# A change to a kernel

A Trainium2 kernel in raw Bass. Each change is traced through the code before it is run; then its result is given, and at the end why.

## The inputs

From the reference program:

~~~python
D_MODEL = 1024
BATCH = 1
SEQ = 256
DEPTH = 2
GRID_W = 64
CTX_LEN = 256
F32 = jnp.float32
EPS = 1e-6
HY_WIDTH = 256
POOL_WINDOWS = (2, 4, 8, 16)
POOL_WIDTH = 256
POOL_GROUP = POOL_WIDTH // len(POOL_WINDOWS)
MLA_HEADS = 8
QK_NOPE = 64
QK_ROPE = 32
V_DIM = 64
Q_LORA = 384
KV_LORA = 256
MLA_WIDTH = MLA_HEADS * V_DIM
D_MIX = HY_WIDTH + POOL_WIDTH + MLA_WIDTH
IN_WIDTH = 3 * HY_WIDTH + POOL_WIDTH + Q_LORA + KV_LORA + QK_ROPE
IN_SPLITS = (3 * HY_WIDTH,
             3 * HY_WIDTH + POOL_WIDTH,
             3 * HY_WIDTH + POOL_WIDTH + Q_LORA,
             3 * HY_WIDTH + POOL_WIDTH + Q_LORA + KV_LORA)
SM_SCALE = (QK_NOPE + QK_ROPE) ** -0.5
ROPE_THETA = 10000.0
Q_BLOCK = 128
SHORT_CONV = 3
FILT_EMB = 33
FILT_BANDS = (FILT_EMB - 1) // 2
FILT_HIDDEN = 64
DECAY_TARGET = 1e-2
FAST_DECAY_PCT = 0.3
SLOW_DECAY_PCT = 1.5
D_FF = 2816
N_EXPERTS = 8
TOP_K = 2
EXPERT_FF = 2816
N_DENSE = (DEPTH + 1) // 2
N_MOE = DEPTH // 2
~~~

The reference program's inputs, by name, type and shape:

~~~text
x: float32 [1, 256, 1024]
c: float32 [1, 1024]
ctx: float32 [1, 256, 1024]
c_ctx: float32 [1024]
norm1_g: float32 [2, 1024]
norm2_g: float32 [2, 1024]
w_ada: float32 [2, 1024, 6144]
b_ada: float32 [2, 6144]
w_in: float32 [2, 1024, 1696]
hy_short_w: float32 [2, 3, 768]
hy_short_b: float32 [2, 768]
filt_w1: float32 [2, 33, 64]
filt_b1: float32 [2, 64]
filt_freq1: float32 [2, 64]
filt_w2: float32 [2, 64, 64]
filt_b2: float32 [2, 64]
filt_freq2: float32 [2, 64]
filt_w3: float32 [2, 64, 512]
hy_bias: float32 [2, 256]
pool_w: float32 [2, 4, 64, 64]
pool_scale: float32 [2, 256]
q_norm_g: float32 [2, 384]
w_uq: float32 [2, 384, 768]
kv_norm_g: float32 [2, 256]
w_ukv: float32 [2, 256, 1024]
w_out: float32 [2, 1024, 1024]
ffn_wg: float32 [1, 1024, 2816]
ffn_wu: float32 [1, 1024, 2816]
ffn_wd: float32 [1, 2816, 1024]
moe_router: float32 [1, 1024, 8]
moe_wg: float32 [1, 8, 1024, 2816]
moe_wu: float32 [1, 8, 1024, 2816]
moe_wd: float32 [1, 8, 2816, 1024]
final_g: float32 [1024]
~~~

## The kernel

This version passes the check below. Parts that the changes do not touch are left out, as marked.

~~~python
import math
from contextlib import ExitStack
import concourse.bass as bass
import numpy as np
from concourse import mybir
F32 = mybir.dt.float32
F32R = mybir.dt.float32r
U32 = mybir.dt.uint32
I32 = mybir.dt.int32
ALU = mybir.AluOpType
ACT = mybir.ActivationFunctionType
AX = mybir.AxisListType
P = 128
D = 1024
L = 256
DEPTH = 2
# ... lines 17 to 29 left out
EPS = 1e-6
FF = 2816
NE = 8
FC = FF // 256
# ... lines 34 to 36 left out
RING = 3
FIRST_RING = 5
BEFORE = 4
XRING = 2 * RING
SLOTS = NE + 4
COLS = SLOTS
# ... lines 43 to 45 left out
LAST = (NE, NE + 2, NE + 4)
KEPT = NE - 1
# ... lines 48 to 54 left out
NPAR = _at
# ... lines 56 to 74 left out
def stream_plan():
    plan = [("ada", 0, i) for i in range(2 * BEFORE - 2)]
# ... lines 77 to 105 left out
def build(nc, io, table):
    with ExitStack() as ctx:
        def sb(name, shape, dt=F32):
            return ctx.enter_context(nc.sbuf_tensor(name, shape, dt))
# ... lines 110 to 118 left out
        rows = sb("rows", [P, 512])
        cpad = sb("cpad", [P, KD, 32])
        par = sb("par", [P, DEPTH, NPAR])
# ... lines 122 to 128 left out
        small = sb("small", [P, 256])
# ... lines 130 to 142 left out
        pick = sb("pick", [P, 2, 256], F32R)
# ... lines 144 to 146 left out
        y_lo = sb("y_lo", [P, D], F32R)
        y_hi = sb("y_hi", [P, D], F32R)
        pickT = sb("pickT", [P, 2, 256], F32R)
        PS = ctx.enter_context(nc.psum_tensor("PS", [P, 8, 512], F32))
        def sem(name):
            return ctx.enter_context(nc.semaphore(name))
        pe_done, act_done, dve_done = sem("pe_done"), sem("act_done"), sem("dve_done")
        raw_full = [sem(f"raw_full{i}") for i in range(FIRST_RING)]
        loaded = {"wide condition": (sem("wide_condition_loaded"), 16), "condition": (sem("condition_loaded"), 32), "start": (sem("start_loaded"), 64), "x": (sem("x_loaded"), 64), "route": (sem("route_tables_loaded"), 64),
                "stored": (sem("stored"), 32)}
        for l in range(DEPTH):
            loaded[f"hy {l}"] = (sem(f"hyena_tables_loaded{l}"), 32)
            loaded[f"pool {l}"] = (sem(f"pool_tables_loaded{l}"), 32)
            loaded[f"kv {l}"] = (sem(f"key_value_weights_loaded{l}"), 16)
            loaded[f"q {l}"] = (sem(f"query_weights_loaded{l}"), 32)
        loaded["rope keys"] = (sem("rope_keys_loaded"), 16)
        x_hi, x_lo, x_used = sem("x_hi"), sem("x_lo"), sem("x_used")
        x_silu, x_h = sem("x_silu"), sem("x_h")
        x_turned, x_thi, x_tlo = sem("x_turned"), sem("x_turned_hi"), sem("x_turned_lo")
# ... lines 166 to 174 stand in the diff
        x_sq, x_root, x_inv, x_out = sem("x_squared"), sem("x_rooted"), sem("x_inverted"), sem("x_out")
        NGR = 3 * FC
        x_full = [sem(f"x_full{i}") for i in range(XRING)]
        def after(name):
            return table["count"].get(name, (None, 1))[1]
        def reader_of(job):
            return act_done if table["count"].get("read " + job, ("act", 1))[0] == "act" else dve_done
        def bank_of(job):
            return PS[:, table["bank"][job], :]
        def A(off, *shape):
            n = int(np.prod(shape))
            assert off + n <= NA
            v = arena[:, off:off + n]
            if len(shape) == 1:
                return v
            letters = "abcd"[:len(shape)]
            kw = {c: s for c, s in zip(letters[1:], shape[1:])}
            return v.rearrange(f"p ({' '.join(letters)}) -> p {' '.join(letters)}", **kw)
# ... lines 193 to 196 left out
        Xtok = A(0, 2, D)
# ... lines 198 to 226 left out
        crow = A(9216, 2, D)
        product = [A(0, D), A(8192, D)]
# ... lines 229 to 242 left out
        squares = A(4096, D)
        acc = A(5120, 2, D)
        gbf = A(7168, D)
        fdiag = A(8192, 8, P)
        rt = A(11264, 64)
        xg = A(9216, KD, 256)
        htmp = A(9216, 2, D)
# ... lines 250 to 255 stand in the diff
        logit_part = A(11416, 2, NE)
        best = A(11432, 2, NE)
# ... lines 258 to 263 left out
        comb_s, place_s, expert_f = A(11328, 2, COLS), A(11352, 2, COLS), A(11376, COLS)
        iota = A(16384, P)
        before = A(16512, P)
        fing = A(16640, D)
# ... lines 268 to 270 left out
        def x_raw(n):
            n = n % XRING
            return raw[:, n, :] if n < RING else more_raw[n - RING]
        plan = stream_plan()
        gindex = {}
        counts = {}
        for g, (kind, e, i) in enumerate(plan):
# ... lines 278 to 280 left out
        NG = len(plan)
        place, use, before_it, users = [], [], [], [[] for _ in range(FIRST_RING)]
# ... lines 283 to 314 left out
        def kept_rows(i):
            return kept[:, i % 2, :]
        def spread_bank(i, tt, n):
            return PS[:, (0 if tt and i in LAST else 6) + n, :]
# ... lines 319 to 347 left out
        def _(eng):
# ... lines 349 to 799 left out
            def gather(m, q):
                if q == 0:
                    eng.wait_ge(x_pick, m + 1)
                    if m >= NE // 2:
                        eng.wait_ge(x_pickTs, m - NE // 2 + 1)
# ... lines 805 to 812 left out
                for kk in range(2):
                    k = 2 * q + kk
                    for tt in range(2):
                        mm(o[:, kk, :], hT_hi[:, k, P * tt:P * tt + P], pick[:, tt, :], start=tt == 0, stop=False)
                        last = mm(o[:, kk, :], hT_lo[:, k, P * tt:P * tt + P], pick[:, tt, :], start=False, stop=tt == 1)
                last.then_inc(x_gather, 1)
            def turn_pick(m):
                eng.wait_ge(x_glo, 4 * m + 4)
                for par in range(2):
# ... lines 822 to 842 stand in the diff
                    eng.wait_ge(x_lo, NGR * i + j + 1)
                    return w_hi[:, x_slot(j), :], w_lo[:, x_slot(j), :]
                def gate_up(s, half):
# ... lines 846 to 848 left out
                    else:
                        eng.wait_ge(x_hi, NGR * i + 1)
# ... lines 851 to 858 stand in the diff
                            mm(PS[:, 0, :], x_hi_own[:, k, :], w_hi[:, x_slot(0), cs], start=k == 0, stop=False)
                            mm(PS[:, 0, :], x_lo_own[:, k, :], w_hi[:, x_slot(0), cs], start=False, stop=False)
                        lo = granule_of(0)[1]
                        for k in range(4):
                            last = mm(PS[:, 0, :], x_hi_own[:, k, :], lo[:, 512 * k:512 * k + 512], start=False, stop=False)
                    for k in range(4 if j else 0):
                        kk, cs = 4 * half + k, slice(512 * k, 512 * k + 512)
                        last = split3(PS[:, s % 2, :], x_hi_own[:, kk, :], x_lo_own[:, kk, :], hi[:, cs], lo[:, cs],
                                      kk == 0, kk == 7)
                    last.then_inc(x_used, 1)
                def turn_h(s):
# ... lines 870 to 872 left out
                    for f in range(2):
                        last = nc.tensor.transpose(PS[:, 2, P * f:P * f + P], hh[:, s % 2, P * f:P * f + P],
                                                   ident[:, :])
                    last.then_inc(x_turned, 1)
                def down(s, fs=(0, 1)):
                    j = fpos[("d", s, 0)]
                    hi, lo = granule_of(j)
                    eng.wait_ge(x_tlo, FC * i + s + 1)
# ... lines 881 to 887 stand in the diff
                            cs = slice(1024 * f + 512 * n, 1024 * f + 512 * n + 512)
                            last = split3(PS[:, 4 + n, :], f_hi[:, s % 2, a], f_lo[:, s % 2, a], hi[:, cs], lo[:, cs],
                                          s == 0 and f == 0, s == FC - 1 and f == 1)
                    if fs[-1]:
                        last.then_inc(x_used, 1)
                m = i // 2
                for s in range(FC):
# ... lines 895 to 904 left out
                        turn_h(s)
                        down(s - 1, (1,))
# ... lines 907 to 913 stand in the diff
                        turn_pick(m)
                    if i == 0 and s == 2:
# ... lines 916 to 923 stand in the diff
                expert_pass(i)
                expert_pass(i + 1)
                last_spread(i + 2)
            eng.wait_ge(*loaded["condition"])
            for l in range(DEPTH):
# ... lines 929 to 948 left out
                else:
# ... lines 950 to 963 left out
                    eng.wait_ge(dve_done, after("plan"))
# ... lines 965 to 970 left out
        def _(eng):
# ... lines 972 to 974 left out
            def upto(g):
                while split["next"] <= min(g, NG - 1):
# ... lines 977 to 984 left out
                    nc.scalar.copy(w_hi[:, slot[n], 0:w], raw_at(n)[:, 0:w]).then_inc(act_done, 1)
                    did(f"hi {n}")
            def condition():
# ... lines 988 to 991 left out
                nc.scalar.copy(cpad[:, :, 0:2], csil[:, :, :]).then_inc(act_done, 1)
# ... lines 993 to 1189 left out
            def attention(l, streams):
                heads, units, first = attention_plan(streams)
                done = 0
                def soften(u):
# ... lines 1194 to 1201 left out
                    for t in range(1 if s else 2):
                        q = slice(0, 512) if s else slice(256 * t, 256 * t + 256)
                        act(prob[:, u % 4, q], o[:, q], ACT.Exp, bias=small[:, 64 + c + t:65 + c + t],
                            accum_out=small[:, 128 + c + t:129 + c + t]).then_inc(act_done, 1)
# ... lines 1206 to 1238 left out
            def gates():
                for half in range(2):
                    eng.wait_ge(pe_done, after(f"gate {half}"))
                    nc.scalar.copy(gbf[:, 512 * half:512 * half + 512], bank_of(f"gate {half}")).then_inc(act_done, 1)
                    did("gb", f"read gate {half}")
            def root_table():
                act(small[:, 249:250], epsb[:, 0:1], ACT.Sqrt).then_inc(act_done, 1)
                did()
            def project_out(l, streams):
# ... lines 1248 to 1250 left out
                for k in range(KD):
                    if k >= 2 and k % 2 == 0:
                        upto(ahead(g, 2 + k // 2))
                    if l and k == 1:
                        eng.wait_ge(*loaded["route"])
                        nc.scalar.copy(rr[:, :, 0:NE], router).then_inc(act_done, 1)
# ... lines 1257 to 1260 left out
                    if l:
                        act(xg[:, k, :], XT[:, k, 256:512], ACT.Copy, scale=gsc[:, 1, 1, k, 1:2]).then_inc(act_done, 1)
                        eng.wait_ge(act_done, did(f"xg {k}"))
                        nc.scalar.copy(hT_hi[:, k, 0:256], xg[:, k, :]).then_inc(act_done, 1)
                        did(f"xghi {k}")
            def residual(tt):
                for half in range(2):
                    eng.wait_ge(pe_done, after(f"xTok {tt} {half}"))
                    nc.scalar.copy(Xtok[:, tt, 512 * half:512 * half + 512], bank_of(f"xTok {tt} {half}")).then_inc(act_done, 1)
# ... lines 1270 to 1275 left out
            def feed_forward():
                for b, (kind, s, half) in enumerate(order):
# ... lines 1278 to 1285 left out
                    if kind == "gu":
# ... lines 1287 to 1295 left out
                        nc.scalar.copy(h_hi[:, f % 4, :], hf[:, f % 2, :]).then_inc(act_done, 1)
# ... lines 1297 to 1301 left out
            def first_high(j):
                eng.wait_ge(pe_done, after(f"used {gindex[('out', 1, 1 + j, 0)]}"))
                eng.wait_ge(x_full[j], 16)
                nc.scalar.copy(w_hi[:, x_slot(j), :], x_raw(j)).then_inc(x_hi, 1)
            def gathered(m, q):
                eng.wait_ge(x_gather, 4 * m + q + 1)
# ... lines 1308 to 1320 stand in the diff
                    eng.wait_ge(rows_stored[i % 2], 16 * ((i - 1) // 2))
                for n in range(2):
                    nc.scalar.copy(kept_rows(i)[:, 512 * n:512 * n + 512], PS[:, 4 + n, :]).then_inc(x_kept, 1)
            def weigh_first(tt):
                eng.wait_ge(rows_back, 64)
                act(acc[:, tt, :], acc[:, tt, :], ACT.Copy, scale=small[:, 46 + tt:47 + tt]).then_inc(x_weighted, 1)
            def high(i, j):
                eng.wait_ge(x_used, NGR * i + j + 1 - RING)
                n = NGR * (i % 2) + j
                eng.wait_ge(x_full[n % XRING], 16 * (FC * (i // 2) + n // XRING + 1))
                nc.scalar.copy(w_hi[:, x_slot(j), :], x_raw(n)).then_inc(x_hi, 1)
            def expert_pass(i):
                def high_turned(s):
                    eng.wait_ge(x_turned, FC * i + s + 1)
                    if i or s > 1:
                        j = fpos[("d", s - 2, 0)] + 1 if s > 1 else 0
                        eng.wait_ge(x_used, NGR * i + j)
                    nc.scalar.copy(f_hi[:, s % 2, :], PS[:, 2, 0:256]).then_inc(x_thi, 1)
                if i:
                    for j in range(0 if i in LAST else 1, RING):
# ... lines 1341 to 1343 left out
                    elif i not in LAST:
                        save_y(i)
                for s in range(FC):
                    if s:
                        high_turned(s - 1)
                    if s + 1 < FC:
                        for j in range(fpos[("gu", s + 1, 0)] if s else RING, fpos[("gu", s + 1, 1)] + 1):
# ... lines 1351 to 1353 left out
                    eng.wait_ge(x_used, NGR * i + fpos[("gu", s, 1)] + 1)
                    act(sg[:, s % 2, :], PS[:, s % 2, 0:256], ACT.Silu).then_inc(x_silu, 1)
                    if s + 1 < FC:
                        high(i, fpos[("d", s, 0)])
                    else:
                        high_turned(s)
                        if i + 1 not in LAST:
                            high(i + 1, 0)
                    if i % 2 and i + 1 < NE and s in (3, 5, 7, 9):
# ... lines 1363 to 1370 stand in the diff
                        gates()
            def last_norm(i):
                save_y(i)
# ... lines 1374 to 1385 stand in the diff
                    gathered(i // 2, q)
                expert_pass(i)
                expert_pass(i + 1)
                last_norm(i + 2)
            epsb = small[:, 250:251]
            for l in range(DEPTH):
# ... lines 1392 to 1413 left out
                else:
# ... lines 1415 to 1426 left out
                    act(small[:, 249:250], epsb[:, 0:1], ACT.Silu).then_inc(act_done, 1)
# ... lines 1428 to 1431 left out
                    eng.wait_ge(dve_done, after("plan"))
# ... lines 1433 to 1438 left out
        def _(eng):
# ... lines 1440 to 1442 left out
            def upto(g):
                while split["next"] <= min(g, NG - 1):
# ... lines 1445 to 1452 left out
                    v.tensor_tensor(w_lo[:, slot[n], 0:w], raw_at(n)[:, 0:w],
                                         w_hi[:, slot[n], 0:w].bitcast(F32), ALU.subtract).then_inc(dve_done, 1)
# ... lines 1455 to 1867 left out
            over, cum, one = rt[:, 16:24], rt[:, 24:32], rt[:, 32:40]
            def choose():
                eng.wait_ge(act_done, after("std 1 2"))
                v.reciprocal(small[:, 2:4], small[:, 10:12]).then_inc(dve_done, 1)
# ... lines 1872 to 1874 left out
                for tt in range(2):
                    v.scalar_tensor_tensor(out=logit_part[:, tt, :], in0=os[tt][:, 0:NE],
                                           scalar=small[:, 2 + tt:3 + tt], in1=logit_shift,
                                           op0=ALU.mult, op1=ALU.add).then_inc(dve_done, 1)
                    did()
                eng.wait_ge(dve_done, did.count)
                for tt in range(2):
                    v.scalar_tensor_tensor(out=logit[:, tt, :], in0=os[tt][:, NE:2 * NE],
                                           scalar=small[:, 2 + tt:3 + tt], in1=logit_part[:, tt, :],
                                           op0=ALU.mult, op1=ALU.add).then_inc(dve_done, 1)
# ... lines 1885 to 1902 left out
                v.tensor_tensor(mask, pairs[:, :, 0, :], pairs[:, :, 1, :], ALU.add).then_inc(dve_done, 1)
                did("mask")
                v.tensor_tensor(small[:, 38:40], best[:, :, 1], best[:, :, 0], ALU.subtract).then_inc(dve_done, 1)
                did("dlogit")
            def token_rows(tt, half):
                eng.wait_ge(pe_done, after(f"xgT {tt} {half}"))
                eng.wait_ge(act_done, after("shift row"))
                two = lambda a: a.rearrange("p (a b) -> p a b", b=256)
                v.scalar_tensor_tensor(out=two(htmp[:, tt, 512 * half:512 * half + 512]),
                                       in0=two(bank_of(f"xgT {tt} {half}")), scalar=small[:, 2 + tt:3 + tt],
                                       in1=shift_row(half), op0=ALU.mult, op1=ALU.add).then_inc(dve_done, 1)
                did(f"ht {tt} {half}", f"read xgT {tt} {half}")
            def token_low(tt, half):
                eng.wait_ge(act_done, after(f"xhi {tt} {half}"))
                own = slice(4 * half, 4 * half + 4), slice(P * tt, P * tt + P)
                v.tensor_tensor(hT_lo[:, own[0], own[1]],
                                htmp[:, tt, 512 * half:512 * half + 512].rearrange("p (k c) -> p k c", c=P),
                                hT_hi[:, own[0], own[1]].bitcast(F32), ALU.subtract).then_inc(dve_done, 1)
                did(f"xlo {tt} {half}")
            def places():
# ... lines 1923 to 1925 left out
                v.scalar_tensor_tensor(out=where, in0=o[:, 0:2 * NE].rearrange("p (t e) -> p t e", e=NE), scalar=1.0,
                                       in1=mask, op0=ALU.add, op1=ALU.mult).then_inc(dve_done, 1)
                did()
                v.tensor_scalar(over, o[:, 16:24], float(P), None, ALU.is_gt).then_inc(dve_done, 1)
                did("read rank")
# ... lines 1931 to 1945 stand in the diff
                        eng.wait_ge(dve_done, did())
# ... lines 1947 to 1965 stand in the diff
                    for src, dst in ((iota8[:, :], expert_f[:, NE + x:NE + x + 1]),
                                     (place_s[:, 0, 0:NE], place_s[:, 0, NE + x:NE + x + 1]),
                                     (place_s[:, 1, 0:NE], place_s[:, 1, NE + x:NE + x + 1]),
                                     (comb[:, 0, :], comb_s[:, 0, NE + x:NE + x + 1]),
                                     (comb[:, 1, :], comb_s[:, 1, NE + x:NE + x + 1])):
# ... lines 1971 to 1977 stand in the diff
                    v.tensor_copy(expert_i[:, :], expert_f[0:1, :]).then_inc(dve_done, 1)
                    did()
                    for x in range(2):
                        v.tensor_scalar(rt[0:1, 40 + x:41 + x], cum[0:1, NE - 1:NE], 2 * x + 0.5, 2.0, ALU.is_gt,
                                        ALU.mult).then_inc(dve_done, 1)
# ... lines 1983 to 1993 stand in the diff
                                           op1=ALU.mult).then_inc(dve_done, 1)
                    eng.wait_ge(dve_done, did())
# ... lines 1996 to 2001 stand in the diff
                    v.tensor_scalar(row_f, row_f, float(EMPTY), None, ALU.add).then_inc(dve_done, 1)
                    eng.wait_ge(dve_done, did())
                    v.tensor_copy(idx8[:, 0, 0:4], row_f).then_inc(dve_done, 1)
                    did("row index")
            def choose_tokens(m):
# ... lines 2007 to 2010 left out
                for par in range(2):
                    for tt in range(2):
                        where = place_s[:, tt, 2 * m + par:2 * m + par + 1]
                        last = v.tensor_scalar(pick[:, tt, P * par:P * par + P], iota, where, None, ALU.is_equal)
                last.then_inc(x_pick, 1)
            def gathered(m, q):
                eng.wait_ge(x_ghi, 4 * m + q + 1)
# ... lines 2018 to 2027 stand in the diff
                                       in1=acc[:, tt, :], op0=ALU.mult, op1=ALU.add).then_inc(x_base, 1)
            def add_gate(tt):
                if tt == 0:
                    eng.wait_ge(act_done, after("gb"))
                eng.wait_ge(x_base, 1 + tt)
                v.tensor_tensor(acc[:, tt, :], acc[:, tt, :], gbf, ALU.mult).then_inc(x_base, 1)
            def add_residual(tt):
                if tt == 0:
                    eng.wait_ge(act_done, after("Xtok"))
# ... lines 2037 to 2061 stand in the diff
                last = v.tensor_tensor(w_lo[:, x_slot(j), q], x_raw(NGR * (i % 2) + j)[:, q],
                                       w_hi[:, x_slot(j), q].bitcast(F32), ALU.subtract)
                if halves[-1]:
                    last.then_inc(x_lo, 1)
            def expert_pass(i):
                def low_turned(s):
                    eng.wait_ge(x_thi, FC * i + s + 1)
                    v.tensor_tensor(f_lo[:, s % 2, :], PS[:, 2, 0:256], f_hi[:, s % 2, :].bitcast(F32),
                                    ALU.subtract).then_inc(x_tlo, 1)
                if i:
                    for j in range(0 if i in LAST else 1, RING):
                        low(i, j)
                    if i > NE and i not in LAST:
                        split_y(i)
# ... lines 2076 to 2081 stand in the diff
                    else:
                        low(i, fpos[("d", s, 0)], (0,))
                    eng.wait_ge(x_silu, FC * i + s + 1)
                    v.tensor_tensor(hh[:, s % 2, :], PS[:, s % 2, 256:512], sg[:, s % 2, :],
                                    ALU.mult).then_inc(x_h, 1)
# ... lines 2087 to 2105 stand in the diff
            def last_norm(i):
                split_y(i)
                f = (i - NE) // 2
# ... lines 2109 to 2118 stand in the diff
                for q in range(4):
                    gathered(i // 2, q)
# ... lines 2121 to 2123 left out
            for l in range(DEPTH):
# ... lines 2125 to 2140 left out
                else:
# ... lines 2142 to 2156 left out
                    eng.wait_ge(dve_done, after("plan"))
# ... lines 2158 to 2163 left out
        def _(eng):
            for j in range(4):
                eng.dma_start(XT[:, 2 * j:2 * j + 2, :], io["x"][:, 2 * j:2 * j + 2, :]).then_inc(loaded["x"][0], 16)
            for g, (kind, e, i) in enumerate(plan):
                w = width(kind)
                b = before_it[g]
                if b is not None and plan[b][0] == "ada":
                    eng.wait_ge(pe_done, after(f"used {b}"))
                elif b is not None and plan[b][0] == "dot":
# ... lines 2173 to 2176 left out
            def expert_stream(i, par, pair, expert):
                for j in range(NGR):
                    n = NGR * par + j
                    if i or j >= XRING:
                        eng.wait_ge(x_lo, NGR * i + j + 1 - XRING)
                    elif j < RING:
                        eng.wait_ge(dve_done, after(f"lo {users[j][-1]}"))
                    else:
                        eng.wait_ge(dve_done, after("projected 1"))
# ... lines 2186 to 2194 stand in the diff
            more = eng.value_load(second[0:1, 0:1], min_val=0, max_val=SLOTS - NE)
            def further(i):
# ... lines 2197 to 2199 left out
            with eng.If(more > 0):
                further(NE)
                with eng.If(more > 2):
                    further(NE + 2)
                    eng.wait_ge(x_out, 6)
                eng.wait_ge(x_out, 4)
            stored = loaded["stored"][0]
            for tt in range(2):
                eng.wait_ge(x_out, tt + 1)
                eng.dma_start(io["y"][P * tt:P * tt + P, :], acc[:, tt, :]).then_inc(stored, 16)
            eng.wait_ge(stored, 32)
        @blk.gpsimd
        def _(eng):
# ... lines 2213 to 2219 left out
            load("start", (par[:, :, :], io["par"]), (ident[:, :], io["ident"]), (ones[:, :], io["ones"]),
# ... lines 2221 to 2242 left out
            def token_low(tt):
                eng.wait_ge(act_done, after(f"xhi {tt} 0"))
                own = slice(P * tt, P * tt + P)
                nc.gpsimd.tensor_tensor(hT_lo[:, 0:4, own], htmp[:, tt, 0:512].rearrange("p (k c) -> p k c", c=P),
                                        hT_hi[:, 0:4, own].bitcast(F32), ALU.subtract).then_inc(x_first_low, 1)
            def row_of(n, tt):
                eng.indirect_dma_start(back[n][:, tt, :], None, io["rows"][:, :],
# ... lines 2250 to 2252 left out
                token_low(tt)
            nc.gpsimd.memset(nothing[0:2, :], 0.0).then_inc(x_empty, 1)
# ... lines 2255 to 2260 stand in the diff
                eng.wait_ge(rows_stored[n], 16 * ((KEPT + n) // 2))
            for tt in range(2):
# ... lines 2263 to 2265 left out
def lay(inputs):
    f = lambda n: np.asarray(inputs[n])
    c = np.ascontiguousarray
    io = {}
    io["x"] = c(np.concatenate([f("ctx")[0], f("x")[0]], axis=0).T.reshape(KD, P, 512).transpose(1, 0, 2))
    io["cvec"] = c(np.stack([f("c_ctx"), f("c")[0]], axis=-1).reshape(KD, P, 2).transpose(1, 0, 2))
    io["crow"] = c(np.broadcast_to(np.stack([f("c_ctx"), f("c")[0]]), (P, 2, D)))
    io["ada"] = c(f("w_ada")[:1, :, :5120].reshape(1, 2, 4, P, 10, 512).transpose(0, 4, 1, 3, 2, 5).reshape(1, 20, P, GRAN))
    dot = f("w_ada").transpose(0, 2, 1).reshape(DEPTH * 24, 2, P, D).transpose(0, 2, 1, 3).reshape(DEPTH * 24, P, GRAN)
# ... lines 2275 to 2281 left out
    def swiglu(wg, wu, wd):
# ... lines 2283 to 2286 left out
        d5 = wd.reshape(n, FC, 2, P, D)
        for i, (kind, s, half) in enumerate(ffn_order()):
# ... lines 2289 to 2306 left out
    par = np.zeros((P, DEPTH, NPAR), np.float32)
# ... lines 2308 to 2334 left out
    C, S = np.cos(ang), np.sin(ang)
# ... lines 2336 to 2340 left out
    tt = (t / (L - 1)).astype(np.float32)
# ... lines 2342 to 2375 left out
def kernel(**inputs):
# ... lines 2377 to 2380 left out
    for final in (False, True):
        nc = _bacc.Bacc("TRN2", target_bir_lowering=False, num_devices=1)
        io = {k: nc.dram_tensor(f"in_{k}", v.shape, F32, kind="ExternalInput").ap() for k, v in data.items()}
        io["y"] = nc.dram_tensor("out_y", (L, D), F32, kind="ExternalOutput").ap()
        io["rows"] = nc.dram_tensor("expert_rows", (KEPT * P + 1, D), F32, kind="Internal").ap()
# ... lines 2386 to 2389 left out
~~~

## The check

Each version is built for the chip and then run in the instruction-level simulator with its race detector on. The run must end, and the outputs must be finite and agree with the reference within bounds. A version can fail by a data race, a semaphore race, a deadlock, NaN or inf, wrong values, a read of memory that it has not written, or a refusal by the build. The simulator fills memory that was never written with NaN and refuses most reads of bytes that still belong to an earlier tile.

## Change 1, to the kernel above

~~~diff
--- before.py
+++ after.py
@@ -166,9 +166,9 @@
         x_pick, x_gather = sem("x_pick"), sem("x_gather")
         x_ghi, x_glo = sem("x_gathered_hi"), sem("x_gathered_lo")
         x_pickT, x_pickTs = sem("x_pickT"), sem("x_pickT_saved")
-        x_yhi, x_y, x_z, x_add = sem("x_y_high"), sem("x_y_split"), sem("x_spread"), sem("x_added")
+        x_yg, x_yhi, x_y, x_z = sem("x_y_gated"), sem("x_y_high"), sem("x_y_split"), sem("x_spread")
         x_first_low = sem("x_first_half_low")
-        x_base, x_part, x_late = sem("x_residual_added"), sem("x_late_part"), sem("x_late_added")
+        x_base, x_late, x_mean = sem("x_residual_added"), sem("x_late_added"), sem("x_first_half_mean")
         x_kept, x_weighted, x_empty = sem("x_rows_kept"), sem("x_rows_weighted"), sem("x_empty_row_zero")
         rows_stored = [sem(f"rows_stored{n}") for n in range(2)]
         empty_stored, rows_back = sem("empty_row_stored"), sem("rows_back")
@@ -250,6 +250,8 @@
         kept = A(8192, 2, D)
         back = [acc, kept]
         nothing = A(19776, 512)
+        gated = A(5120, D)
+        slot_weight = small[:, 54:56]
         row_f = A(11496, 4)
         row_ok = A(11500, 4)
         logit = A(11400, 2, NE)
@@ -822,21 +824,27 @@
                     for tt in range(2):
                         last = nc.tensor.transpose(PS[:, 3, 256 * par + P * tt:256 * par + P * tt + P],
                                                    pick[:, tt, P * par:P * par + P].bitcast(F32), ident[:, :])
+                eng.wait_ge(dve_done, after("weights of slots" if m < NE // 2 else "plan"))
+                for par in range(2):
+                    for tt in range(2):
+                        last = mm(PS[:, 2, 256 + par:257 + par], pick[:, tt, P * par:P * par + P].bitcast(F32),
+                                  comb_s[:, tt, 2 * m + par:2 * m + par + 1], start=tt == 0, stop=tt == 1)
                 last.then_inc(x_pickT, 1)
-            def spread(i, tt):
-                eng.wait_ge(x_y, 2 * (i - NE) + 2)
+            def spread(i, tts):
                 eng.wait_ge(x_pickTs, (i - 1) // 2 - NE // 2 + 2)
                 if i > NE:
-                    eng.wait_ge(x_add, 2 * (i - NE) + (0 if i in LAST else tt))
-                else:
-                    eng.wait_ge(act_done, after("gb"))
+                    eng.wait_ge(x_late, 4 * (i - NE) + 2 * tts[0])
                 of = (i - 1) % 2
                 for n in range(2):
-                    q = slice(512 * n, 512 * n + 512)
-                    o = spread_bank(i, tt, n)
-                    mm(o, pickT[:, of, P * tt:P * tt + P], y_hi[:, q], start=True, stop=False)
-                    last = mm(o, pickT[:, of, P * tt:P * tt + P], y_lo[:, q], start=False, stop=True)
-                last.then_inc(x_z, 1)
+                    eng.wait_ge(x_yhi, 2 * (i - NE) + n + 1)
+                    for tt in tts:
+                        mm(spread_bank(i, tt, n), pickT[:, of, P * tt:P * tt + P], y_hi[:, 512 * n:512 * n + 512],
+                           start=True, stop=False)
+                eng.wait_ge(x_y, 2 * (i - NE) + 2)
+                for tt in tts:
+                    for n in range(2):
+                        mm(spread_bank(i, tt, n), pickT[:, of, P * tt:P * tt + P], y_lo[:, 512 * n:512 * n + 512],
+                           start=False, stop=True).then_inc(x_z, 1)
             def expert_pass(i):
                 x_hi_own, x_lo_own = tokens_of(i)
                 def granule_of(j):
@@ -851,8 +859,8 @@
                     if half == 0 and (i or s >= 2):
                         eng.wait_ge(x_h, FC * i + max(s - 1, 0))
                     if half == 0 and s == 0 and i in LAST:
-                        eng.wait_ge(x_add, 2 * (i - NE) + 2)
-                        eng.wait_ge(x_sq, i - NE + 2)
+                        eng.wait_ge(x_late, 4 * (i - NE) + 4)
+                        eng.wait_ge(x_sq, 2 * (i - NE) + 4)
                     if j == 0:
                         for k in range(4):
                             cs = slice(512 * k, 512 * k + 512)
@@ -881,7 +889,7 @@
                     if s == 0 and 0 < i < NE:
                         eng.wait_ge(x_kept, 2 * i)
                     elif s == 0 and i:
-                        eng.wait_ge(x_y, 2 * (i - NE) + 2)
+                        eng.wait_ge(x_yg, 2 * (i - NE) + 2)
                     for f in fs:
                         a = slice(P * f, P * f + P)
                         for n in range(2):
@@ -907,7 +915,7 @@
                     elif s:
                         down(s - 1)
                     if i > NE and i not in LAST and s in (2, 4):
-                        spread(i, s // 4)
+                        spread(i, (s // 4,))
                     if i % 2 and i + 1 < NE and s in (3, 5, 7, 9):
                         gather(m + 1, (s - 3) // 2)
                     if i % 2 == 0 and s == 6 and i + 2 >= NE:
@@ -916,8 +924,7 @@
                         gates()
                 down(FC - 1)
             def last_spread(i):
-                spread(i, 0)
-                spread(i, 1)
+                spread(i, (0, 1))
             def further(i):
                 for q in range(4):
                     gather(i // 2, q)
@@ -1308,13 +1315,14 @@
                 nc.scalar.copy(gathered_to(m, q)[0], gather_bank(m, q)).then_inc(x_ghi, 1)
             def save_pick(m):
                 eng.wait_ge(x_pickT, m - NE // 2 + 2)
+                nc.scalar.copy(slot_weight, PS[:, 2, 256:258])
                 nc.scalar.copy(pickT[:, :, :], PS[:, 3, :].rearrange("p (a b) -> p a b", b=256)).then_inc(x_pickTs, 1)
             def save_y(i):
-                eng.wait_ge(x_used, NGR * i)
                 if i > NE:
-                    eng.wait_ge(x_z, 2 * (i - NE))
+                    eng.wait_ge(x_z, 4 * (i - NE))
                 for n in range(2):
-                    nc.scalar.copy(y_hi[:, 512 * n:512 * n + 512], PS[:, 4 + n, :]).then_inc(x_yhi, 1)
+                    eng.wait_ge(x_yg, 2 * (i - NE) + n + 1)
+                    nc.scalar.copy(y_hi[:, 512 * n:512 * n + 512], gated[:, 512 * n:512 * n + 512]).then_inc(x_yhi, 1)
             def keep_rows(i):
                 eng.wait_ge(x_used, NGR * i)
                 if i > 2:
@@ -1363,8 +1371,9 @@
                         gathered(i // 2 + 1, (s - 3) // 2)
                     if i % 2 == 0 and s == 6 and i + 2 >= NE:
                         save_pick(i // 2)
-                    if i == KEPT and s in (5, 6):
-                        weigh_first(s - 5)
+                    if i == KEPT and s == 4:
+                        weigh_first(0)
+                        weigh_first(1)
                     if i == 0 and s == 0:
                         diagonal()
                     if i == 0 and s == 3:
@@ -1374,12 +1383,15 @@
                 f = (i - NE) // 2
                 act(small[:, 249:250], epsb[:, 0:1], ACT.Sqrt)
                 for tt in range(2):
-                    eng.wait_ge(x_late, 2 * (i - NE) + tt + 1)
-                    if f or tt:
-                        eng.wait_ge(x_root, 2 * f + tt)
-                    act(squares, Xtok[:, tt, :], ACT.Square, accum_out=small[:, 34 + tt:35 + tt]).then_inc(x_sq, 1)
-                    eng.wait_ge(x_sq, 2 * f + tt + 1)
-                    act(small[:, 36 + tt:37 + tt], small[:, 34 + tt:35 + tt], ACT.Sqrt, bias=epsb[:, 0:1],
+                    for n in range(2):
+                        eng.wait_ge(x_late, 4 * (i - NE) + 2 * tt + n + 1)
+                        if f or tt:
+                            eng.wait_ge(x_sq, 4 * f + 2 * tt + n - 1)
+                        act(squares[:, 512 * n:512 * n + 512], Xtok[:, tt, 512 * n:512 * n + 512], ACT.Square,
+                            accum_out=small[:, 34 + 2 * tt + n:35 + 2 * tt + n]).then_inc(x_sq, 1)
+                    eng.wait_ge(x_sq, 4 * f + 2 * tt + 2)
+                    eng.wait_ge(x_mean, 2 * f + tt + 1)
+                    act(small[:, 50 + tt:51 + tt], small[:, 35 + 2 * tt:36 + 2 * tt], ACT.Sqrt, bias=small[:, 52 + tt:53 + tt],
                         scale=1.0 / D).then_inc(x_root, 1)
             def further(i):
                 for q in range(4):
@@ -1931,15 +1943,17 @@
                 eng.wait_ge(dve_done, did.count - 1)
                 v.tensor_scalar(where, where, 1.0, None, ALU.subtract).then_inc(dve_done, 1)
                 eng.wait_ge(dve_done, did())
-            def plan_passes(s):
-                if s == 1:
+            def plan_passes(n):
+                if n == 0:
                     eng.wait_ge(act_done, after("elogit"))
                     v.tensor_scalar(small[:, 46:48], small[:, 40:42], 1.0, None, ALU.add).then_inc(dve_done, 1)
                     eng.wait_ge(dve_done, did())
                     v.reciprocal(small[:, 46:48], small[:, 46:48]).then_inc(dve_done, 1)
                     eng.wait_ge(dve_done, did())
                     v.tensor_tensor(small[:, 48:50], small[:, 40:42], small[:, 46:48], ALU.mult).then_inc(dve_done, 1)
-                    eng.wait_ge(dve_done, did())
+                    did("two weights")
+                if n == 1:
+                    eng.wait_ge(dve_done, after("two weights"))
                     for tt in range(2):
                         v.tensor_scalar(comb[:, tt, :], onehot[:, 2 * tt, :], small[:, 46 + tt:47 + tt], None,
                                         ALU.mult).then_inc(dve_done, 1)
@@ -1947,19 +1961,26 @@
                         v.scalar_tensor_tensor(out=comb[:, tt, :], in0=onehot[:, 2 * tt + 1, :],
                                                scalar=small[:, 48 + tt:49 + tt], in1=comb[:, tt, :],
                                                op0=ALU.mult, op1=ALU.add).then_inc(dve_done, 1)
-                        did()
+                        did("weights of experts")
+                if n == 2:
                     v.tensor_copy(expert_f[:, 0:NE], iota8[:, :]).then_inc(dve_done, 1)
-                    eng.wait_ge(dve_done, did())
+                    did("experts of slots")
+                    eng.wait_ge(dve_done, after("weights of experts"))
                     v.tensor_copy(comb_s[:, :, 0:NE], comb[:, :, :]).then_inc(dve_done, 1)
-                    did()
-                if s == 2:
+                    did("weights of slots")
+                if n == 3:
                     v.tensor_copy(cum[:, 0:1], over[:, 0:1]).then_inc(dve_done, 1)
-                    eng.wait_ge(dve_done, did())
-                    for e in range(1, NE):
+                    did("cum 0")
+                if n in (3, 4):
+                    for e in range(1, NE // 2) if n == 3 else range(NE // 2, NE):
+                        eng.wait_ge(dve_done, after(f"cum {e - 1}"))
                         v.tensor_tensor(cum[:, e:e + 1], cum[:, e - 1:e], over[:, e:e + 1], ALU.add).then_inc(dve_done, 1)
-                        eng.wait_ge(dve_done, did())
-                if 3 <= s < 3 + COLS - NE:
-                    x = s - 3
+                        did(f"cum {e}")
+                if 5 <= n < 5 + COLS - NE:
+                    x = n - 5
+                    if x == 0:
+                        eng.wait_ge(dve_done, after(f"cum {NE - 1}"))
+                        eng.wait_ge(dve_done, after("experts of slots"))
                     v.scalar_tensor_tensor(out=one, in0=cum, scalar=float(x + 1), in1=over, op0=ALU.is_equal,
                                            op1=ALU.mult).then_inc(dve_done, 1)
                     eng.wait_ge(dve_done, did())
@@ -1971,7 +1992,7 @@
                         v.tensor_tensor_reduce(rt[:, 40:48], one, src, 1.0, 0.0, ALU.mult, ALU.add,
                                                dst).then_inc(dve_done, 1)
                         eng.wait_ge(dve_done, did())
-                if s == 3 + COLS - NE:
+                if n == 5 + COLS - NE:
                     v.tensor_scalar(place_s[:, :, NE:COLS], place_s[:, :, NE:COLS], float(P), None,
                                     ALU.subtract).then_inc(dve_done, 1)
                     did()
@@ -1983,11 +2004,12 @@
                         eng.wait_ge(dve_done, did())
                     v.tensor_tensor(second[:, :], rt[0:1, 40:41], rt[0:1, 41:42], ALU.add).then_inc(dve_done, 1)
                     eng.wait_ge(dve_done, did("plan"))
-                if s == 4 + COLS - NE:
+                if n == 6 + COLS - NE:
                     for c in range(4):
                         v.tensor_tensor_reduce(rt[:, 40:48], onehot[:, c, :], place_s[:, c // 2, 0:NE], 1.0, 0.0, ALU.mult,
                                                ALU.add, row_f[:, c:c + 1]).then_inc(dve_done, 1)
                         eng.wait_ge(dve_done, did())
+                if n == 7 + COLS - NE:
                     v.tensor_scalar(row_ok, row_f, float(P), None, ALU.is_lt).then_inc(dve_done, 1)
                     eng.wait_ge(dve_done, did())
                     v.scalar_tensor_tensor(out=row_ok, in0=small[:, 42:46], scalar=float(KEPT), in1=row_ok, op0=ALU.is_lt,
@@ -1996,6 +2018,7 @@
                     v.scalar_tensor_tensor(out=row_f, in0=small[:, 42:46], scalar=float(P), in1=row_f, op0=ALU.mult,
                                            op1=ALU.add).then_inc(dve_done, 1)
                     eng.wait_ge(dve_done, did())
+                if n == 8 + COLS - NE:
                     v.scalar_tensor_tensor(out=row_f, in0=row_f, scalar=float(EMPTY), in1=row_ok, op0=ALU.subtract,
                                            op1=ALU.mult).then_inc(dve_done, 1)
                     eng.wait_ge(dve_done, did())
@@ -2018,10 +2041,21 @@
                 hi, lo = gathered_to(m, q)
                 v.tensor_tensor(lo, gather_bank(m, q), hi.bitcast(F32), ALU.subtract).then_inc(x_glo, 1)
             def split_y(i):
-                for n in range(2):
-                    q = slice(512 * n, 512 * n + 512)
+                eng.wait_ge(x_used, NGR * i)
+                eng.wait_ge(x_pickTs, (i - 1) // 2 - NE // 2 + 2)
+                if i > NE:
+                    eng.wait_ge(x_z, 4 * (i - NE))
+                    eng.wait_ge(x_out, (i - NE) // 2 * 2 + 2 if i % 2 else i - NE)
+                else:
+                    eng.wait_ge(x_base, 6)
+                of = (i - 1) % 2
+                halves = [slice(512 * n, 512 * n + 512) for n in range(2)]
+                for n, q in enumerate(halves):
+                    v.scalar_tensor_tensor(out=gated[:, q], in0=PS[:, 4 + n, :], scalar=slot_weight[:, of:of + 1],
+                                           in1=gbf[:, q], op0=ALU.mult, op1=ALU.mult).then_inc(x_yg, 1)
+                for n, q in enumerate(halves):
                     eng.wait_ge(x_yhi, 2 * (i - NE) + n + 1)
-                    v.tensor_tensor(y_lo[:, q], PS[:, 4 + n, :], y_hi[:, q].bitcast(F32), ALU.subtract).then_inc(x_y, 1)
+                    v.tensor_tensor(y_lo[:, q], gated[:, q], y_hi[:, q].bitcast(F32), ALU.subtract).then_inc(x_y, 1)
             def add_rows(tt):
                 eng.wait_ge(x_weighted, tt + 1)
                 v.scalar_tensor_tensor(out=acc[:, tt, :], in0=kept[:, tt, :], scalar=small[:, 48 + tt:49 + tt],
@@ -2037,25 +2071,12 @@
                 eng.wait_ge(x_base, 3 + tt)
                 v.tensor_tensor(Xtok[:, tt, :], Xtok[:, tt, :], acc[:, tt, :], ALU.add).then_inc(x_base, 1)
             def add_late(i, tt):
-                c = 2 * (i - NE) + tt
-                eng.wait_ge(x_z, c + 1)
-                if c:
-                    eng.wait_ge(x_late, c)
-                else:
-                    eng.wait_ge(x_base, 6)
-                halves = [slice(512 * n, 512 * n + 512) for n in range(2)]
-                for n, q in enumerate(halves):
-                    v.tensor_tensor(acc[:, tt, q], spread_bank(i, tt, n), gbf[:, q],
-                                    ALU.mult).then_inc(x_add if n else x_part, 1)
-                for n, q in enumerate(halves):
-                    if n:
-                        eng.wait_ge(x_add, c + 1)
-                    else:
-                        eng.wait_ge(x_part, c + 1)
-                    last = v.scalar_tensor_tensor(out=Xtok[:, tt, q], in0=acc[:, tt, q],
-                                                  scalar=comb_s[:, tt, i - 1:i], in1=Xtok[:, tt, q],
-                                                  op0=ALU.mult, op1=ALU.add)
-                last.then_inc(x_late, 1)
+                for n in range(2):
+                    q = slice(512 * n, 512 * n + 512)
+                    eng.wait_ge(x_z, 4 * (i - NE) + 2 * tt + n + 1)
+                    if i > NE:
+                        eng.wait_ge(x_late, 4 * (i - NE))
+                    v.tensor_tensor(Xtok[:, tt, q], spread_bank(i, tt, n), Xtok[:, tt, q], ALU.add).then_inc(x_late, 1)
             def low(i, j, halves=(0, 1)):
                 eng.wait_ge(x_hi, NGR * i + j + 1)
                 q = slice(1024 * halves[0], 1024 * halves[-1] + 1024)
@@ -2076,6 +2097,14 @@
                 for s in range(FC):
                     if s:
                         low_turned(s - 1)
+                    if s % 2 and i in (0, 2, 4):
+                        plan_passes(5 * (i // 2) + s // 2)
+                    if i == KEPT and s in (5, 6):
+                        add_rows(s - 5)
+                    if i == KEPT and s in (7, 8):
+                        add_gate(s - 7)
+                    if i == KEPT and s == 9:
+                        add_residual(0)
                     if s + 1 < FC:
                         for j in range(fpos[("gu", s + 1, 0)] if s else RING, fpos[("gu", s + 1, 1)] + 1):
                             low(i, j)
@@ -2087,19 +2116,13 @@
                     low(i, fpos[("d", s, 0)], (0, 1) if s + 1 < FC else (1,))
                     if i > NE and i not in LAST and s in (2, 4):
                         add_late(i, s // 4)
-                    if i == KEPT and s in (6, 7):
-                        add_rows(s - 6)
-                    if i == KEPT and s in (8, 9):
-                        add_gate(s - 8)
-                    if i == KEPT and s in (9, 10):
-                        add_residual(s - 9)
+                    if i == KEPT and s == 9:
+                        add_residual(1)
                     if i % 2 and i + 1 < NE:
                         if s == 1:
                             choose_tokens(i // 2 + 1)
                         if s in (3, 5, 7, 9):
                             gathered(i // 2 + 1, (s - 3) // 2)
-                    if i == 0:
-                        plan_passes(s)
                 low_turned(FC - 1)
                 if i + 1 not in LAST:
                     low(i + 1, 0)
@@ -2109,10 +2132,13 @@
                 for tt in range(2):
                     add_late(i, tt)
                 for tt in range(2):
+                    eng.wait_ge(x_sq, 4 * f + 2 * tt + 1)
+                    v.tensor_scalar(small[:, 52 + tt:53 + tt], small[:, 34 + 2 * tt:35 + 2 * tt], 1.0 / D, EPS, ALU.mult,
+                                    ALU.add).then_inc(x_mean, 1)
                     eng.wait_ge(x_root, 2 * f + tt + 1)
-                    v.reciprocal(small[:, 36 + tt:37 + tt], small[:, 36 + tt:37 + tt]).then_inc(x_inv, 1)
+                    v.reciprocal(small[:, 50 + tt:51 + tt], small[:, 50 + tt:51 + tt]).then_inc(x_inv, 1)
                     eng.wait_ge(x_inv, 2 * f + tt + 1)
-                    v.scalar_tensor_tensor(out=acc[:, tt, :], in0=Xtok[:, tt, :], scalar=small[:, 36 + tt:37 + tt],
+                    v.scalar_tensor_tensor(out=acc[:, tt, :], in0=Xtok[:, tt, :], scalar=small[:, 50 + tt:51 + tt],
                                            in1=fing, op0=ALU.mult, op1=ALU.mult).then_inc(x_out, 1)
             def further(i):
                 choose_tokens(i // 2)
@@ -2186,9 +2212,6 @@
                     src = io["moe"][i, j] if expert is None else io["moe"][bass.ds(expert, 1), j].rearrange(
                         "a p n -> (a p) n")
                     eng.dma_start(x_raw(n), src).then_inc(x_full[n % XRING], 16)
-                    if 0 < i < NE and j == XRING + RING:
-                        eng.wait_ge(x_kept, 2 * i)
-                        eng.dma_start(io["rows"][P * (i - 1):P * i, :], kept_rows(i)).then_inc(rows_stored[i % 2], 16)
             for i in range(NE):
                 expert_stream(i, i % 2, i // 2, None)
             eng.wait_ge(dve_done, after("plan"))
@@ -2255,6 +2278,9 @@
             eng.wait_ge(x_empty, 1)
             eng.dma_start(io["rows"][EMPTY:EMPTY + 1, :].rearrange("a (p c) -> (a p) c", c=512),
                           nothing[0:2, :]).then_inc(empty_stored, 16)
+            for i in range(1, NE):
+                eng.wait_ge(x_kept, 2 * i)
+                eng.dma_start(io["rows"][P * (i - 1):P * i, :], kept_rows(i)).then_inc(rows_stored[i % 2], 16)
             eng.wait_ge(dve_done, after("row index"))
             eng.wait_ge(empty_stored, 16)
             for n in range(2):
~~~

### Trace

1. The diff in order.
- Semaphores: `x_add` and `x_part` go; `x_yg` and `x_mean` come.
- New views: `gated = A(5120, D)` and `slot_weight = small[:, 54:56]`.
- `turn_pick`: four matmuls into bank 2, columns 256:258. `spread`: takes a tuple of `tts`, four `x_z` counts per slot.
- `gate_up` and `down`: new counts on `x_late`, `x_sq`, `x_yg`.
- ACT: `save_pick` copies the weights, `save_y` reads `gated`, `weigh_first` moves to s == 4, and the squares are taken by halves.
- DVE: `plan_passes` is spread over passes 0, 2, 4; `split_y` gates; `add_late` is one add; the norm uses `small` 50:54; the KEPT work moves.
- Row stores move from the sync queue to gpsimd.

2. Arithmetic. Previously Xtok gained `(pickT·y) * gbf * comb_s`. Now `turn_pick` forms, for slot row p, the sum over tokens of `pick * comb_s`, which is the weight of that row's token, or 0 for an empty row. `split_y` multiplies the row by that weight and by `gbf`, and the spread scatters it. The gate is a row over columns, shared by tokens, so the factors commute. Both matmul operands are fp32 (`.bitcast(F32)` and `comb_s`), with one output column. The value is the same.

3. Which weights does each i read? At i=6, m=3 uses columns 6 and 7. `save_pick(3)` waits `x_pickT >= 1` and raises `x_pickTs` to 1. `split_y(8)` waits 7//2-4+2 = 1 and takes `of = 1`, expert 7. `split_y(9)` waits 2, which `save_pick(4)` gives at pass 8, s=6, with `of = 0`, slot 8. `split_y(10)` takes `of = 1`, slot 9. All match. The new weight copy carries no increment, but the `pickT` copy behind it on ACT does; ACT is a strict FIFO in the Trainium skill's PSUM page, and `choose_tokens` likewise increments only on its last instruction.

4. Is `comb_s` written when PE reads it? For m=3 the wait is "weights of slots", done at n=2, pass 0, s=5. For m >= 4 it is "plan", at n=9, pass 2, s=9. No PE-to-DVE cycle appears.

5. `plan_passes` by hand: s = 1, 3, 5, 7, 9 gives n = 0..4 in pass 0, 5..9 in pass 2, 10..14 in pass 4. With COLS-NE = 4, n = 5..8 are the extra slots, 9 the plan, 10, 11, 12 the rows. Nothing is skipped. Same-engine reads across calls: "two weights" waited at n=1; "weights of experts" at n=2; `cum {e-1}` at each e; `cum 7` and "experts of slots" at n=5. `row_f` is waited inside n=10 and n=11. "row index" comes in pass 4, before gpsimd needs it in pass 7. Whether hidden `onehot` shares arena bytes with something written in passes 1 to 4 is in left-out lines.

6. `gated` covers `acc[:, 0, :]`. For i=8, `split_y` waits `x_base >= 6`: two adds, two gates, two residuals, so `acc` is consumed. Later waits on `x_out`: i=9 gives 2, i=10 gives 2, i=11 gives 4, i=12 gives 4, each the count of finished norms. Does the output DMA read `acc` early? It sits behind `eng.wait_ge(x_out, 4)` or 6 inside the Ifs, so the view is never overwritten under the DMA.

7. The y chain. DVE increments `x_yg` twice, ACT copies to `y_hi` on each, DVE subtracts after `x_yhi`. `y_hi` and `y_lo` are rewritten only after `x_z >= 4*(i-NE)`. Each slot yields four: (0,1) at once, or two plus two. In this chain banks 4 and 5 are now read only by the gating op, and `down` waits `x_yg` 2*(i-NE)+2 before rewriting them. Closed.

8. Spread banks. At i=8, banks 6, 7 (tt 0) and 0, 1 (tt 1): `x_yhi` follows `x_yg`, which follows DVE's `hh` reads and the wait for six `x_base`, itself behind "gb". At i=9, tt=0 waits `x_late >= 4`, tt=1 waits 6, so banks 6 and 7 are free. Each bank holds one open group. `add_late` waits 2*tt+n+1, the order in which the low matmuls increment. Pass 8 reuses banks 0 and 1 after `x_late >= 4`.

9. Bank 2. `turn_pick` runs at s=6 behind `down(5)`, which waits `x_tlo` for step 5, so both readers of columns 0:256 are finished. `start=True` clears bits of the bank, but no sum is open there. Afterwards ACT reads columns 256:258 in `save_pick` while PE may go on to `turn_h(6)` in columns 0:256. Is that ordered? `turn_h`'s waits are left out; the printed `x_h(6)` comes from `x_silu(6)`, which ACT issues before `save_pick`, so printed lines do not order it. The bytes are disjoint, so only a bank collision remains. In time, ACT reads after `high(d 6)`, about 2 µs after `down(5)`. PE first does `turn_pick`, then, if the hidden order is the natural one, twelve 512-column matmuls of `gate_up(7, 0)`. Overlap is unlikely, but this stays open as a possible conflict. `low_turned(6)` waits `x_thi(6)`, which ACT issues after `save_pick`: ordered.

10. The norm. For square c = 4f+2tt+n the wait is c-1, which covers the square two earlier that wrote the same half. Sums land in 34..37, clear of `dlogit` at 38:40. DVE forms sum0/D + EPS after `x_sq` 4f+2tt+1; ACT waits `x_mean` and takes Sqrt(sum1/D + bias). DVE then waits `x_root`. The order is x_sq, x_mean, x_root in both loops, with no cycle. Round f+1 rewrites 50:54 only behind `x_mean` and `x_root`. `gate_up` waits 2*(i-NE)+4 squares: 4 at i=8, 8 at i=10. Columns 50:56 of `small` have no other printed user.

11. KEPT pass. ACT weighs both tiles at s=4 after `rows_back`; DVE adds at 5 and 6, gates at 7 and 8, adds residuals at 9. `x_base` thresholds 1, 2, 3, 4 are met in that order. `rows_back` depends on `x_kept` 14 from pass 7's opening, so DVE blocks nothing it needs.

12. Row stores. Gpsimd issues i = 1..7 after `x_kept` 2i. `keep_rows(3)` waits 16 on `rows_stored[1]`, so two DMAs never share a counter in flight. Final waits are 48 and 64, matching three and four stores. The gpsimd work printed after the loop is needed only in pass 7.

13. The riskiest new access is the weight column in bank 2: its write is closed by `x_tlo` through `down(5)`, while its ACT read against the next transpose rests on timing and disjoint bytes. Next is `gated` over `acc`, closed by `x_base` 6 and `x_out`. All counts, values and waits agree, so the forecast is a pass, with a bank conflict as the chief alternative.

Verdict before the run: it passes the check (chance of passing: 70 in 100).

### Result

The version failed with a data race.

~~~text
PsumBankConflict: PSUM bank conflict (core 0): PE WRITE(PS) and the earlier Activation READ(PS) both use PSUM bank 2, partitions 0-31, and nothing orders them: the earlier instruction is Activation instruction #880 and engine PE is only synchronized with Activation instructions through #878.
Prior Instruction I-12866 : ACT TensorCopy wait:S[x_pickT]>=1 out=[dt.float32@small_set+54:[[256, 128], [1, 2]]] in=[dt.float32@PS_set+1280:[[4096, 128], [1, 2]]] 
Current Instruction I-7783 :  PE Matmult wait:S[x_turned_lo]>=72 out=[dt.float32@PS_set+1024:[[4096, 128], [1, 128]]] in=[dt.float32@ident_set:[[128, 128], [1, 128]], dt.float32@arena_set+4608:[[20352, 128], [1, 128]]] start_tensor_calc=True stop_tensor_calc=True is_transpose=True tile_size=(128, 128) tile_position=(0, 0) 
~~~

## Trying a fix

Step 9 of the trace left this open. PE's transpose at 1024, `PS[:, 2, 0:128]`, waits `S[x_turned_lo]>=72`, that is FC * 6 + 6, likely `turn_h(6)`. Activation #880 reads 1280 (columns 256:258) into `small+54`; PE knows only #878. A repair needs `x_pickTs` before it.

~~~diff
--- before.py
+++ after.py
@@ -879,4 +879,6 @@
                     if i or s:
                         eng.wait_ge(x_tlo, FC * i + s)
+                    if i % 2 == 0 and s == 6 and i + 2 >= NE:
+                        eng.wait_ge(x_pickTs, i // 2 - NE // 2 + 2)
                     for f in range(2):
                         last = nc.tensor.transpose(PS[:, 2, P * f:P * f + P], hh[:, s % 2, P * f:P * f + P],
~~~

The wait asks for 1, 2 and 3 at passes 6, 8 and 10. Its increment sits on the copy behind the weight read, in ACT order, so the read is finished. `save_pick` needs only `x_pickT` and uses that precede `turn_h(6)`, so no cycle appears. The hidden call order likely puts `turn_h(6)` after `turn_pick`, as the message suggests. What remains is a later fault in the norm, the row stores or the gated rows. Chance of passing: 82 in 100.

The patched version passed the check.

The pass confirms that the added wait orders the read before the transpose; the patched version was not run on a chip. It cures the fault. `turn_h(6)` can no longer overlap the read, nor the bank 3 copy behind it, which the conflict did not require. The try guessed at the left-out call order. Whether the run entered passes 8 and 10, which hang on `more`, is not shown, so those waits are not proven.

## Why change 1 failed

The PSUM page of the Trainium skill decides this: two engines must be kept apart per bank and quadrant, and disjoint columns do not help. Before the change `save_pick` read only bank 3, and the count on `x_tlo` covered the printed readers of bank 2 in the expert passes.

By the same page, overlap on a chip raises an error, and colliding readers mostly get wrong data. Whether these two would overlap in time is not known.

The trace in hindsight. Step 9 went wrong in its verdict. It found that "printed lines do not order it" and then concluded "Overlap is unlikely". It let the matmuls of `gate_up(7, 0)` on PE, set against an ACT read about 2 µs after `down(5)`, stand in for a wait. The check fails on accesses that nothing orders, however far apart they run.

The increment on ACT after the read is `x_pickTs`. Before the patch, the printed waits on it in PE were in `gather` (for m >= 4) and `spread`, both later. `low_turned(6)` is ordered behind the read, as the step says, but that orders DVE, and its `x_tlo` reaches PE only for later steps.

Step 13 carried the mistake on: it called the place the riskiest access, admitted that it "rests on timing", and still wrote that all waits agree. The patched version puts a wait on `x_pickTs` where the step had relied on time.

To carry over. When a change puts a small matmul result in spare columns of a PSUM bank that other work reuses, find the waits that order the new write and each read of the new columns against every access that another engine makes anywhere in that bank and quadrant. Here the missing one was between the ACT read and the next PE write. Distance in time or disjoint columns is no substitute.
